# A change to a kernel

A Trainium2 kernel in raw Bass. Each change is traced through the code before it is run; then its result is given, and at the end why.

## The inputs

From the reference program:

~~~python
D_MODEL = 1024
BATCH = 1
SEQ = 1024
DEPTH = 1
DEC_BATCH = 8
DEC_SEQ = 4
PAST_LEN = 1024
PAGE_SIZE = 128
A_HEAD_DIM = 64
A_WIDTH = D_MODEL // 2
A_HEADS = A_WIDTH // A_HEAD_DIM
A_GROUPS = 2
A_HPG = A_HEADS // A_GROUPS
A_STATE = 64
A_CONV = 4
A_CONV_DIM = A_WIDTH + 2 * A_GROUPS * A_STATE
A_CHUNK = 128
B_CH = 16
B_WIDTH = D_MODEL // 2
B_GROUPS = B_WIDTH // B_CH
B_STATE = 64
C_HEAD_DIM = 64
C_WIDTH = D_MODEL // 2
C_HEADS = C_WIDTH // C_HEAD_DIM
C_KV_HEADS = 2
C_GQA = C_HEADS // C_KV_HEADS
C_KV_WIDTH = C_KV_HEADS * C_HEAD_DIM
WINDOW = 128
REL_BUCKETS = 32
REL_MAX_DIST = 128
D_FF = -(-8 * D_MODEL // (3 * 256)) * 256
N_BRANCH = 3
EPS = 1e-6
OFF_Z = 0
OFF_XBC = OFF_Z + A_WIDTH
OFF_DT = OFF_XBC + A_CONV_DIM
OFF_U = OFF_DT + A_HEADS
OFF_Q = OFF_U + B_WIDTH
OFF_K = OFF_Q + C_WIDTH
OFF_V = OFF_K + C_KV_WIDTH
OFF_GATE = OFF_V + C_KV_WIDTH
IN_COLS = OFF_GATE + N_BRANCH * D_MODEL
kernel_name = 'hybrid_ssd_s5_swa_step'
~~~

The reference program's inputs, by name, type and shape:

~~~text
x_prompt: float32 [1, 1024, 1024]
x_sample: float32 [8, 4, 1024]
state_ssd: float32 [1, 8, 8, 64, 64]
state_conv: float32 [1, 8, 3, 768]
state_s5_re: float32 [1, 8, 32, 64]
state_s5_im: float32 [1, 8, 32, 64]
cache_k: float32 [1, 8, 128, 2, 64]
cache_v: float32 [1, 8, 128, 2, 64]
norm1_w: float32 [1, 1024]
w_in: float32 [1, 1024, 5640]
conv_w: float32 [1, 4, 768]
conv_b: float32 [1, 768]
ssd_a_log: float32 [1, 8]
ssd_dt_bias: float32 [1, 8]
ssd_d: float32 [1, 8]
ssd_norm_w: float32 [1, 512]
s5_lam_re: float32 [1, 32, 64]
s5_lam_im: float32 [1, 32, 64]
s5_log_dt: float32 [1, 32]
s5_b_re: float32 [1, 32, 64, 16]
s5_b_im: float32 [1, 32, 64, 16]
s5_c_re: float32 [1, 32, 16, 64]
s5_c_im: float32 [1, 32, 16, 64]
s5_d: float32 [1, 32, 16]
s5_w_glu: float32 [1, 512, 1024]
attn_sinks: float32 [1, 8]
w_br_a: float32 [1, 512, 1024]
w_br_b: float32 [1, 512, 1024]
w_br_c: float32 [1, 512, 1024]
w_out: float32 [1, 1024, 1024]
norm2_w: float32 [1, 1024]
w_ffn_up: float32 [1, 1024, 5632]
w_ffn_down: float32 [1, 2816, 1024]
rel_bias: float32 [32, 8]
final_norm_w: float32 [1024]
~~~

## The kernel

This version passes the check below. Parts that the changes do not touch are left out, as marked.

~~~python
from contextlib import ExitStack
import math
import numpy as np
import concourse.bass as bass
from concourse import mybir
F32 = mybir.dt.float32
F32R = mybir.dt.float32r
BF16 = mybir.dt.bfloat16
ACT = mybir.ActivationFunctionType
ALU = mybir.AluOpType
AX = mybir.AxisListType
P = 128
D = 1024
SEQ = 1024
NSEQ, DSEQ = 8, 4
SMP = NSEQ * DSEQ
T = SEQ + SMP
KD = D // P
NBLK = SEQ // P
# ... lines 20 to 22 left out
HD = 64
# ... lines 24 to 26 left out
CHUNKS = [(0, 384), (384, 384), (768, T - 768)]
NEG = -1e30
NBUCKET = 32
FFN_PASSES = [6, 6, 5, 5]
# ... lines 31 to 34 left out
UNIT0, TILE0, TILE_END = {}, {}, []
_u = _m = 0
for _name, _n, _per in STAGES:
    UNIT0[_name], TILE0[_name] = _u, _m
# ... lines 39 to 42 left out
UNITS = _u
# ... lines 44 to 48 left out
def buckets(dist):
    n = np.maximum(dist, 0)
    exact = NBUCKET // 2
    nf = np.maximum(n, 1).astype(np.float32)
# ... lines 53 to 55 left out
PCOL = {}
# ... lines 57 to 96 left out
def build(nc, io):
    NG = 32
# ... lines 99 to 102 left out
    ps_all = top.enter_context(nc.psum_tensor("ps", [P, 8, 512], F32))
    acc = [ps_all[:, n, :] for n in range(3)]
    bank = [ps_all[:, n, :] for n in range(8)]
    def sb(stack, name, shape, dt=F32):
        return stack.enter_context(nc.sbuf_tensor(name, shape, dt))
    def sem(name):
        return top.enter_context(nc.semaphore(name))
    HH = sb(top, "HH", [P, KD, T], F32R)
    HL = sb(top, "HL", [P, KD, T], F32R)
    WRAW = sb(top, "WRAW", [P, 2, 1024])
    WH = sb(top, "WH", [P, 2, 1024], F32R)
    WL = sb(top, "WL", [P, 2, 1024], F32R)
    GT = sb(top, "GT", [P, T])
# ... lines 116 to 119 left out
    ZERO = sb(top, "ZERO", [P, 1])
    RC = sb(top, "RC", [P, NBLK + 1])
    def prm(name, a=0, n=None):
        at, width = PCOL[name]
        return PRM[:, at + a:at + (width if n is None else a + n)]
    IDENT = prm("ident")
# ... lines 126 to 171 left out
    PU = sb(p2, "PU", [P, 8, T])
    PX = sb(p2, "PX", [P, 12, T])
    pc = ExitStack()
    pdt = ExitStack()
    DTT = sb(pdt, "DTT", [P, 10, 9, 8])
# ... lines 177 to 215 left out
    VN = GT[0:DSEQ, 0:NSEQ * P]
# ... lines 217 to 223 left out
    p2.close()
    p5 = ExitStack()
    FH = sb(p5, "FH", [P, 6, T], F32R)
    FL = sb(p5, "FL", [P, 6, T], F32R)
    X1 = sb(p5, "X1", [P, KD, T])
    FS = sb(p5, "FS", [P, 3, 384])
# ... lines 230 to 236 stand in the diff
        return sem("dma_" + name)
    w_hi, et_half, vn_half = sem("w_high"), sem("exp_acum_half"), sem("v_new_half")
# ... lines 239 to 245 stand in the diff
    SFN = {}
    def SF(name):
        return SP_[:, SFN.setdefault(name, len(SFN)), :]
    def conv_finish(dve, stt, i):
        dve.wait_ge(th_ok, i + 1)
        stt(PX[:, i, :], TH[:, i % 2, :], 1.0, CV[:, i % 2, :], ALU.add, ALU.mult).then_inc(xbc_ok, 1)
    def softplus_and_cumsum(dve, do, sync, tt, ts, stt):
# ... lines 253 to 256 left out
        do(tt(f(0)[:, 0:8, :], bank[3][:, 0:64].rearrange("p (a b) -> p a b", b=8),
              bc(prm("dt_bias").unsqueeze(1), [P, 8, 8]), ALU.add))
        do(tt(f(0)[0:SMP, 8, :], bank[3][0:SMP, 64:72], prm("dt_bias")[0:SMP, :], ALU.add))
        sync()
        do(ts(f(1), f(0), -1.0, ALU.mult))
# ... lines 262 to 264 left out
        dve.sem_inc(dt_m, 1)
# ... lines 266 to 285 left out
        tt(f(6), f(5), bc(DTT[:, 9, 0, :].unsqueeze(1), [P, 9, 8]), ALU.mult).then_inc(ap_ok, 1)
    s_par, s_x = dma_sem("params"), [dma_sem(f"x{k}") for k in range(KD)]
    s_hot = dma_sem("bucket_selection")
    s_raw = [dma_sem(f"weights{i}") for i in range(2)]
    consts_ok, split_ok = sem("consts_ok"), sem("weights_split")
    acc_done = [sem(f"acc_done{n}") for n in range(3)]
    acc_free = [sem(f"acc_free{n}") for n in range(3)]
    sq_done, sq_used = sem("square_done"), sem("square_added")
    ns_done, rs_sq, rs_ok = sem("norm_sum_done"), sem("root_done"), sem("rstd_ready")
    hf_done, h_hi, h_lo = sem("h_full"), sem("h_high"), sem("h_low")
# ... lines 296 to 304 left out
    s_out = dma_sem("outputs")
# ... lines 306 to 323 left out
                                       sem("probs_ready"))
    tp_mm, pt_ok, pv_mm, yc_ok = sem("probs_transposed"), sem("pt_ready"), sem("pv_done"), sem("y_c_ready")
    s_ks, ks_ok, s_vc, vn_mm, vn_ok = (dma_sem("k_cache"), sem("k_all_ready"), dma_sem("v_cache"),
                                       sem("v_new_transposed"), sem("v_new_ready"))
    yh_hi, yh_lo = sem("y_high"), sem("y_low")
    s_gt = [dma_sem(f"gate_loaded{i}") for i in range(2)]
# ... lines 330 to 339 stand in the diff
    tscr = nc.dram_tensor("gate_scratch", (24, P, T), F32, kind="Internal").ap()
    def blk(a, n):
        return a[:, P * n:P * n + P]
    def as_steps(a, n0, nb):
        return a[:, 0:SEQ].rearrange("p (s n c) -> p n s c", s=SUB, c=CB)[:, n0:n0 + nb]
    def as_blocks(a, nb):
        return a[:, 0:nb * P].rearrange("p (n s c) -> p n s c", s=SUB, c=CB)
    def bc(a, shape):
        return a.broadcast_to(shape)
    def x_wait(eng, k):
        eng.wait_ge(s_x[k], 16)
    def ssd_wait(eng, k):
        eng.wait_ge(ya_ok, NBLK + 1)
    def x1_wait(stage):
        def wait(eng, k):
            for n in range(3):
                eng.wait_ge(acc_free[n], TILE0[stage] + k + 1)
        return wait
    NORMS = [
        dict(tiles=KD, width=D, src=lambda k: X0[:, k, :], source_ready=x_wait, sq=[SQ[:, 0, :], SQ[:, 1, :]], acc=ACC, root=RS, hf=HF,
# ... lines 360 to 371 stand in the diff
        for k in range(m["tiles"]):
            g = SQ_BASE[q] + k
            m["source_ready"](nc.scalar, k)
            if k >= 2:
                nc.scalar.wait_ge(sq_used, g - 1)
            nc.scalar.activation(m["sq"][k % 2][:], m["src"](k), ACT.Square).then_inc(sq_done, 1)
            if beside is not None:
                beside(k)
    def norm_roots_act(q):
        m = NORMS[q]
        nc.scalar.wait_ge(ns_done, q + 1)
        for rows, c0, c1 in ((P, 0, NBLK), (SMP, NBLK, NBLK + 1)):
            nc.scalar.activation(RC[0:rows, c0:c1], bank[3][0:rows, c0:c1], ACT.Sqrt, bias=prm("eps")[0:rows],
                                 scale=1.0 / m["width"]).then_inc(rs_sq, 1)
        for n, (c0, w) in enumerate(CHUNKS):
            nc.scalar.wait_ge(rs_all, 3 * q + n + 1)
            nc.scalar.copy(m["root"][:, c0:c0 + w], bank[3 + n][:, 0:w]).then_inc(rs_ok, 1)
    def norm_add_dve(q, k):
        m, dve = NORMS[q], nc.vector
        g = SQ_BASE[q] + k
        dve.wait_ge(sq_done, g + 1)
        if k == 0:
            dve.tensor_copy(m["acc"][:], m["sq"][0][:]).then_inc(sq_used, 1)
        else:
            dve.wait_ge(sq_used, g)
            dve.tensor_tensor(m["acc"][:], m["acc"][:], m["sq"][k % 2][:], ALU.add).then_inc(sq_used, 1)
    def norm_sum_dve(q, first=0):
        m, dve = NORMS[q], nc.vector
        for k in range(first, m["tiles"]):
            norm_add_dve(q, k)
# ... lines 402 to 407 stand in the diff
        for j in range(NBLK + 1):
            w = P if j < NBLK else SMP
            last = nc.tensor.matmul(bank[3][0:w, j:j + 1], m["acc"][:, P * j:P * j + w], prm("ones", 0, 1), start=True,
                                    stop=True)
        last.then_inc(ns_done, 1)
        nc.tensor.wait_ge(rc_ok, 2 * q + 2)
        for j in range(NBLK + 1):
            w = P if j < NBLK else SMP
            last = nc.tensor.matmul(bank[3 + j // 3][:, P * (j % 3):P * (j % 3) + w], bc(RC[0:w, j:j + 1], [w, P]),
                                    IDENT[0:w, 0:w], start=True, stop=True)
            if j % 3 == 2:
                last.then_inc(rs_all, 1)
    def pool_low(q, i):
        return q == 2 and i % 3 == 1
    def low_wait(eng, q, i):
        by_pool = sum(pool_low(q, x) for x in range(i + 1))
# ... lines 424 to 454 stand in the diff
            if beside is not None:
                beside(i)
    def y_dst(j):
        return PX[:, j, :] if j < 4 else PU[:, j - 4, :]
    ATTN_STEPS = [*range(NBLK), None, *range(NBLK, 2 * NBLK)]
    NSTEP = len(ATTN_STEPS)
# ... lines 461 to 467 stand in the diff
        sp.dma_start(PRM[:], io["params"]).then_inc(s_par, 16)
        for k in range(KD):
            sp.dma_start(X0[:, k, :], io["x"][k]).then_inc(s_x[k], 16)
        for u in range(2):
            sp.dma_start(WRAW[:, u, :], io["w"][u]).then_inc(s_raw[u], 16)
        sp.dma_start(HOT[:], io["hot"]).then_inc(s_hot, 16)
        sp.dma_start(RTAB[:], io["rtab"]).then_inc(s_hot, 16)
        sp.dma_start(BC[:], io["bc"]).then_inc(s_bc, 16)
        sp.dma_start(S0[:], io["s0"]).then_inc(s_bc, 16)
        def weights(i, u, slot):
            sp.wait_ge(split_ok, u - 1)
            sp.dma_start(WRAW[:, slot, :], io["w"][bass.ds(u, 1)].rearrange("a p n -> (a p) n")).then_inc(s_raw[slot], 16)
        with sp.Fori(1, UNITS // 2) as i:
            for slot in range(2):
# ... lines 482 to 487 stand in the diff
        nc.gpsimd.memset(ZERO[:], 0.0).then_inc(consts_ok, 1)
        pool.wait_ge(s_par, 16)
        nc.gpsimd.tensor_copy(IDB[:], IDENT).then_inc(consts_ok, 1)
        nc.gpsimd.tensor_copy(MASKB[:], prm("mask")).then_inc(consts_ok, 1)
        nc.gpsimd.tensor_copy(MASKSB[:], prm("mask_s")[0:SMP, :]).then_inc(consts_ok, 1)
        pool.wait_ge(consts_ok, 4)
        def split(slot, loaded, lows_before, tiles_done):
            pool.wait_ge(s_raw[slot], loaded)
            if tiles_done is not None:
                pool.wait_ge(acc_done[2], tiles_done)
            nc.gpsimd.tensor_tensor(WH[:, slot, :], WRAW[:, slot, :], bc(ZERO[:, 0:1], [P, 1024]),
                                    ALU.add).then_inc(w_hi, 1)
            pool.wait_ge(w_hi, lows_before + 1)
            nc.gpsimd.tensor_tensor(WL[:, slot, :], WRAW[:, slot, :], WH[:, slot, :].bitcast(F32),
                                    ALU.subtract).then_inc(split_ok, 1)
        def norm_lows():
            for i in range(3 * KD):
                if pool_low(2, i):
                    n, k = divmod(i, KD)
                    c0, w = CHUNKS[n]
# ... lines 508 to 520 stand in the diff
                with pool.Fori(0, pairs) as i:
                    for s in range(2):
                        v = u + s
                        split(v % 2, i * 16 + 16 * (v // 2 + 1), i * 2 + v, i * (2 * d) + need[v])
                u += 2 * pairs
# ... lines 526 to 540 stand in the diff
        fences = [0]
        def fence(inst):
            fence_set(inst)
            fence_wait()
        def fence_set(inst):
            inst.then_inc(row_tile, 1)
            fences[0] += 1
        def fence_wait():
            pe.wait_ge(row_tile, fences[0])
        def tile(no, slot, koff, nk, RH, RL, kbase=0, before=None, chunks=range(3)):
            for n in chunks:
                c0, w = CHUNKS[n]
                if not (isinstance(no, int) and no == 0):
                    pe.wait_ge(acc_free[n], no)
# ... lines 555 to 561 stand in the diff
            pe.wait_ge(split_ok, u + 1)
            for args, kw in tiles:
                tile(args[0], slot, *args[1:], **kw)
        def gate(g, chunks=range(3)):
            u = (UNIT0["gates1"] + g) if g < 12 else (UNIT0["gates2"] + g - 12)
            no = (TILE0["gates1"] + g) if g < 12 else (TILE0["gates2"] + g - 12)
            unit(u, u % 2, [((no, 0, KD, HH, HL), dict(chunks=chunks))])
        def simple_loop(name, pairs, nk, RH, RL, skip=0, kbase=0, before=None):
            u0, t0 = UNIT0[name] + skip, TILE0[name] + skip
            with pe.Fori(0, pairs) as i:
                for s in range(2):
                    unit(i * 2 + (u0 + s), (u0 + s) % 2, [((i * 2 + (t0 + s), 0, nk, RH, RL, kbase), dict(before=before))])
        def first_unit(name, before, pairs=4, nk=KD, RH=HH, RL=HL):
            for s in range(2):
# ... lines 576 to 581 stand in the diff
            for n, (c0, w) in enumerate(CHUNKS):
                if no > 0:
                    pe.wait_ge(acc_free[n], no)
                for k in range(KD):
# ... lines 586 to 592 stand in the diff
        norm_sum_pe(0)
        pe.wait_ge(s_hot, 32)
        for i in range(18):
            half, q = divmod(i, 9)
            if i >= 2:
                pe.wait_ge(bias_ev, i - 1)
            r = 64 * half
            nc.tensor.matmul(bank[6 + i % 2][r:r + 8, 0:BSTEP], RTAB[r:r + NBUCKET + 1, :],
                             HOT[r:r + NBUCKET + 1, q * BSTEP:(q + 1) * BSTEP], start=True, stop=True).then_inc(bias_mm, 1)
        for j in range(4):
            unit(j, j % 2, [((j, 0, KD, HH, HL),
                             dict(before=(lambda n, k: pe.wait_ge(h_lo, 8 * n + k + 1)) if j == 0 else None))])
        pe.wait_ge(w_ok, 1)
        pe.wait_ge(bias_ev, 18)
        for pr in range(NP):
            for part, wt in ((0, W_re), (1, W_im)):
                last = nc.tensor.matmul(bank[7][:, pr * 32:(pr + 1) * 32], wt[:, pr, :],
                                        CDG[:, part, pr, :, :].rearrange("p e h -> p (e h)"),
# ... lines 611 to 684 left out
        def dt_rows():
            for n in range(3):
                pe.wait_ge(acc_free[n], TILE0["proj"] + 7)
            for n in range(NBLK):
                nc.tensor.transpose(bank[3][:, n * 8:n * 8 + 8], blk(DTF[0:8, :], n), IDENT[0:8, 0:8])
            nc.tensor.transpose(bank[3][0:SMP, 64:72], DTF[0:8, SEQ:T], IDENT[0:8, 0:8]).then_inc(dt_tr, 1)
# ... lines 691 to 706 left out
        def ssd_chunk(n):
            smp = n == NBLK
            rows = SMP if smp else P
# ... lines 710 to 716 left out
            nc.tensor.transpose(bank[4][0:rows, 0:P], cols(PX[:, 4, :]), IDENT).then_inc(tr_mm, 1)
# ... lines 718 to 768 left out
            else:
                gate(21, [0])
                for b in range(NSEQ):
                    if b % 4 == 0:
                        pe.wait_ge(btm_ok, b // 4 + 1)
                    if b >= 2:
                        pe.wait_ge(h_ok, NBLK + b)
# ... lines 776 to 810 left out
        pe.wait_ge(h_ok, NBLK + 1 + NSEQ)
        norm_sum_pe(1)
        gate(22)
        pe.wait_ge(rs_ok, 6)
        scores(0)
        gate(23)
        pe.wait_ge(ye_ok, NBLK + 1)
# ... lines 818 to 824 left out
        def branch(t, chunks):
# ... lines 826 to 829 left out
            if t % 2 == 0 and chunks[0] == 0:
                pe.wait_ge(split_ok, u + 1)
# ... lines 832 to 851 left out
        def pv(p):
# ... lines 853 to 867 left out
            n, kv = divmod(a, 2)
            vt = PX[:, 7, 0:SEQ].rearrange("p (n d) -> p n d", n=NBLK)
# ... lines 870 to 873 left out
        for p in range(NSTEP):
# ... lines 875 to 877 left out
            if t is not None and p < NSTEP - 1:
                branch(t, [0, 1])
            transposed_probs(p)
            if t is not None and p < NSTEP - 1:
                branch(t, [2])
            pv(p)
# ... lines 884 to 891 stand in the diff
                first_pair("up0", lambda n, k: low_wait(pe, 2, 8 * n + k))
# ... lines 893 to 901 stand in the diff
        def out_dma(dst, src):
            act.dma_start(dst, src).then_inc(s_out, 16)
            outs[0] += 1
        def outs_landed():
            act.wait_ge(s_out, 16 * outs[0])
        def evict(no, dst):
            for n, (c0, w) in enumerate(CHUNKS):
                act.wait_ge(acc_done[n], no + 1)
                nc.scalar.copy(dst[:, c0:c0 + w], acc[n][:, 0:w]).then_inc(acc_free[n], 1)
        def evicted(no):
            for n in range(3):
                act.wait_ge(acc_free[n], no + 1)
        def gate(g):
            no = (TILE0["gates1"] + g) if g < 12 else (TILE0["gates2"] + g - 12)
            if g >= 1:
                act.wait_ge(s_gst, 16 * g)
            for n, (c0, w) in enumerate(CHUNKS):
                act.wait_ge(acc_done[n], no + 1)
                nc.scalar.activation(GT[:, c0:c0 + w], acc[n][:, 0:w], ACT.Tanh, scale=0.5).then_inc(acc_free[n], 1)
            evicted(no)
            act.dma_start(tscr[g], GT[:]).then_inc(s_gst, 16)
        act.wait_ge(s_par, 16)
        nc.scalar.activation(SF("step"), prm("log_dt"), ACT.Exp).then_inc(step_ok, 1)
# ... lines 925 to 937 left out
        norm_split_act(0, beside=bias_row)
        act.wait_ge(h_lo, 24)
# ... lines 940 to 943 left out
        for j in range(4):
            for n, (c0, w) in enumerate(CHUNKS):
                nb = min(w // P, NBLK - c0 // P)
                act.wait_ge(acc_done[n], j + 1)
# ... lines 948 to 950 left out
                last.then_inc(acc_free[n], 1)
# ... lines 952 to 958 left out
        for t in range(DSEQ):
            src = bass.AP(tensor=uscr.tensor, offset=SEQ + t * NSEQ, ap=[[T, 16], [16 * T, NG], [1, NSEQ]])
            act.dma_start(U[t * 16:(t + 1) * 16, :, CH + 1:YC], src).then_inc(s_uld, 16)
            act.dma_start(U[(t + 4) * 16:(t + 5) * 16, :, YC:UC], src).then_inc(s_uld, 16)
# ... lines 963 to 1005 left out
        for i in range(4):
            no = TILE0["glu"] + 2 * i
            for n, (c0, w) in enumerate(CHUNKS):
                act.wait_ge(acc_done[n], no + 1)
                nc.scalar.activation(GLT[:, n, 0:w], acc[n][:, 0:w], ACT.Sigmoid).then_inc(acc_free[n], 1)
        evicted(TILE0["proj"] - 1)
        act.dma_start(SCV[:], io["scv"]).then_inc(s_scv, 16)
        nc.scalar.activation(DTT[:, 9, 0, :], prm("a_log"), ACT.Exp).then_inc(ea_ok, 1)
# ... lines 1014 to 1034 left out
        act.dma_start(H0[:], io["h0"]).then_inc(s_h0, 16)
        for n in range(NBLK + 1):
            smp = n == NBLK
            rows = SMP if smp else P
# ... lines 1039 to 1041 left out
            nc.scalar.copy(BT[0:rows, :], bank[4][0:rows, 0:P]).then_inc(bt_ok, 1)
# ... lines 1043 to 1051 left out
            act.sem_inc(et_ok, 1)
# ... lines 1053 to 1056 left out
            for h in range(8):
                dst = LS[:, 0, h, :] if smp else L[:, h, :]
                last = nc.scalar.activation(dst, bank[5 + h // 4][0:rows, (h % 4) * rows:(h % 4 + 1) * rows], ACT.Exp,
                                            bias=DTT[0:rows, 7, n, h:h + 1])
# ... lines 1061 to 1068 left out
        act.wait_ge(h_ok, NBLK + 1 + NSEQ)
# ... lines 1070 to 1100 left out
        def y_high(q):
            for j in range(4):
                src = [PU[:, j, :], PX[:, j, :], PU[:, 4 + j, :]][q]
                nc.scalar.copy(HH[:, (4, 0, 4)[q] + j, :], src).then_inc(yh_hi, 1)
        def load_gate(t):
            q, j = divmod(t, 8)
            if t >= 2:
                act.wait_ge(acc_free[2], TILE0["branch"] + t - 1)
# ... lines 1109 to 1131 left out
        act.wait_ge(acc_done[2], TILE_END[UNIT0["branch"] - 1])
# ... lines 1133 to 1139 left out
        act.sem_inc(vn_ok, 1)
# ... lines 1141 to 1144 left out
        act.dma_start(KS[:, :, 0:P], io["ks"]).then_inc(s_ks, 16)
        act.dma_start(VC[:], io["vc"]).then_inc(s_vc, 16)
        for p in range(NSTEP):
# ... lines 1148 to 1155 left out
            if ATTN_STEPS[p] is None:
                out_dma(io["kns"], KS[:, :, DSEQ:P + DSEQ])
                out_dma(io["vns"][P - DSEQ:P], VN.rearrange("p (s d) -> p s d", s=NSEQ))
                out_dma(io["vns"][0:P - DSEQ], VC[DSEQ:P, :, :])
# ... lines 1160 to 1163 left out
        def x_again(k):
            act.dma_start(X1[:, k, :], io["x"][k]).then_inc(s_x[k], 16)
        for t in range(17, 24):
            load_gate(t)
            if t in (17, 19, 21):
                x_again((t - 17) // 2)
        act.wait_ge(acc_done[2], TILE0["out"])
        act.wait_ge(mix_ok, 72)
        for n, (c0, w) in enumerate(CHUNKS):
            for k in range(KD):
# ... lines 1174 to 1181 stand in the diff
            t0 = TILE0[f"up{p}"]
            for f in range(nf):
                no = t0 + 2 * f
                for n, (c0, w) in enumerate(CHUNKS):
                    act.wait_ge(acc_done[n], no + 1)
                    nc.scalar.activation(FS[:, n, 0:w], acc[n][:, 0:w], ACT.Silu).then_inc(acc_free[n], 1)
                if f == 0 and p > 0:
                    act.wait_ge(acc_done[2], t0)
                for n, (c0, w) in enumerate(CHUNKS):
                    act.wait_ge(acc_free[n], no + 2)
# ... lines 1192 to 1207 stand in the diff
        def do(ins):
            ins.then_inc(chain, 1)
            count[0] += 1
        def sync():
            dve.wait_ge(chain, count[0])
        def tt(out, a, b, op=ALU.mult):
            return nc.vector.tensor_tensor(out, a, b, op)
        def ts(out, a, s1, op0, s2=None, op1=None):
            if op1 is None:
                return nc.vector.tensor_scalar(out, a, s1, None, op0)
            return nc.vector.tensor_scalar(out, a, s1, s2, op0, op1)
        def stt(out, a, s, b, op0=ALU.mult, op1=ALU.mult):
            return nc.vector.scalar_tensor_tensor(out=out, in0=a, scalar=s, in1=b, op0=op0, op1=op1)
# ... lines 1221 to 1254 left out
        dve.sem_inc(red_ok, 1)
# ... lines 1256 to 1261 left out
        def unit(re, im):
            do(tt(t4[0], re, re))
            do(tt(t4[1], im, im))
            sync()
            do(tt(t4[0], t4[0], t4[1], ALU.add))
            sync()
            do(ts(t4[0], t4[0], -0.5, ALU.mult, 1.5, ALU.add))
            sync()
            do(tt(re, re, t4[0]))
            do(tt(im, im, t4[0]))
            sync()
# ... lines 1273 to 1330 left out
        dve.sem_inc(w_ok, 1)
# ... lines 1332 to 1334 left out
        def sq(o_re, o_im, re, im):
# ... lines 1336 to 1347 left out
        dve.sem_inc(off_ok, 1)
# ... lines 1349 to 1482 left out
        for n in range(NBLK + 1):
            smp = n == NBLK
            rows = SMP if smp else P
# ... lines 1486 to 1495 left out
            if smp:
                tt(cdf[:, 0:4 * SMP].rearrange("p (k q) -> p k q", k=4), etf[:, 0:4 * SMP].rearrange("p (k q) -> p k q", k=4),
                   bc(c.unsqueeze(1), [P, 4, SMP])).then_inc(cd_ok, 1)
            else:
                tt(CD[:], ET[:], bc(c.unsqueeze(1), [P, 4, P])).then_inc(cd_ok, 1)
# ... lines 1501 to 1510 left out
            tt(XD[0:rows].rearrange("p (h d) -> p h d", d=HD), XS[0:rows].rearrange("p (h d) -> p h d", d=HD),
               bc(DE[0:rows, :].unsqueeze(2), [rows, 8, HD])).then_inc(xd_ok, 1)
# ... lines 1513 to 1521 left out
            dve.sem_inc(mm_ok, 1)
# ... lines 1523 to 1545 left out
        for half in range(2):
            if half == 1:
                dve.wait_ge(ss_mm, NBLK + 4)
            else:
                dve.wait_ge(bt_ok, NBLK + 1)
            tt(BTM, bc(BT[0:SMP, :].unsqueeze(1), [SMP, 4, P]),
               bc(prm("seqmask", 4 * half, 4)[0:SMP, :].unsqueeze(2), [SMP, 4, P])).then_inc(btm_ok, 1)
            for b in range(4 * half, 4 * half + 4):
# ... lines 1554 to 1556 left out
                dve.wait_ge(ss_mm, NBLK + b + 1)
# ... lines 1558 to 1560 left out
        dve.wait_ge(rs_ok, 6)
        for k in range(4):
            stt(PX[:, k, :], PX[:, k, :], prm("ssd_norm", k, 1), ZR[:], ALU.mult, ALU.mult).then_inc(yn_ok, 1)
        dve.wait_ge(s_bias[1], 8 * 16)
        def maxima(p):
            a = ATTN_STEPS[p]
            smp, first = a is None, a is not None and a < 2
# ... lines 1568 to 1591 left out
            dve.sem_inc(sb_rd, 1)
# ... lines 1593 to 1601 left out
            dve.sem_inc(sm_ok, 1)
        def probs(p):
# ... lines 1604 to 1611 left out
            tt(z, z, bc(m[:, 5, :].unsqueeze(2), [P, 4, w])).then_inc(p_ok, 1)
        def y_low(q):
            for j in range(4):
                src = [PU[:, j, :], PX[:, j, :], PU[:, 4 + j, :]][q]
                k = (4, 0, 4)[q] + j
                dve.wait_ge(yh_hi, 4 * q + j + 1)
                tt(HL[:, k, :], src, HH[:, k, :].bitcast(F32), ALU.subtract).then_inc(yh_lo, 1)
        mt = [0]
        def mix(t):
# ... lines 1621 to 1623 left out
            for n, (c0, w) in enumerate(CHUNKS):
                dve.wait_ge(acc_done[n], no + 1)
# ... lines 1626 to 1628 left out
                stt(half, GTB[:, t % 2, c0:c0 + w], 1.0, acc[n][:, 0:w], ALU.add, ALU.mult).then_inc(acc_free[n], 1)
                dve.wait_ge(acc_free[n], no + 1)
                dst = y_dst(j)[:, c0:c0 + w]
                if q == 0:
                    ts(dst, half, 0.5, ALU.mult).then_inc(mix_ok, 1)
                else:
                    dve.wait_ge(mix_ok, mt[0])
                    stt(dst, half, 0.5, dst, ALU.mult, ALU.add).then_inc(mix_ok, 1)
# ... lines 1637 to 1651 left out
        for p in range(NSTEP):
# ... lines 1653 to 1661 left out
            if branch_at(p) is not None and p < NSTEP - 1:
# ... lines 1663 to 1666 left out
            mix(t)
        i = 0
        for n, (c0, w) in enumerate(CHUNKS):
            for k in range(KD):
                i += 1
                dve.wait_ge(mx_hi, i)
# ... lines 1673 to 1679 stand in the diff
                for n, (c0, w) in enumerate(CHUNKS):
                    dve.wait_ge(acc_done[n], no + 1)
                    tt(X1[:, k, c0:c0 + w], X1[:, k, c0:c0 + w], acc[n][:, 0:w], ALU.add).then_inc(acc_free[n], 1)
# ... lines 1683 to 1690 stand in the diff
            t0 = TILE0[f"up{p}"]
            for f in range(nf):
                no = t0 + 2 * f
                for n, (c0, w) in enumerate(CHUNKS):
                    dve.wait_ge(acc_done[n], no + 2)
                    dve.wait_ge(acc_free[n], no + 1)
                    if ff > 0:
                        dve.wait_ge(f_lo, 3 * ff - 2 + n)
                    tt(FM[:, n, 0:w], FS[:, n, 0:w], acc_of(no + 1, n)[:, 0:w]).then_inc(acc_free[n], 1)
                for n, (c0, w) in enumerate(CHUNKS):
                    dve.wait_ge(f_hi, 3 * ff + n + 1)
# ... lines 1702 to 1711 stand in the diff
    import concourse.bacc as _bacc
    from concourse.bass_utils import run_bass_kernel_spmd as _run
    a = {k: _np.asarray(v) for k, v in inputs.items()}
    f32 = _np.float32
    def cols(x):
        p = x["p"].reshape(NBLK, CB, SUB, -1).transpose(0, 2, 1, 3).reshape(SEQ, -1)
        s = x["s"].reshape(NSEQ, DSEQ, -1).transpose(1, 0, 2).reshape(SMP, -1)
# ... lines 1719 to 1722 left out
    def tiles(w, c0, n):
# ... lines 1724 to 1739 left out
    down = tiles(a["w_ffn_down"][0], 0, KD)
# ... lines 1741 to 1760 left out
    def rows(v):
# ... lines 1762 to 1776 left out
    def pairs(v):
# ... lines 1778 to 1797 left out
    outs = {"y": (KD, P, T), "ssd_p": (P, 4, HD), "conv_p": (P, 6, 3), "conv_s": (P, 6, 24), "s5p": (P, 2, 16),
# ... lines 1799 to 1801 left out
    io, arrays = {}, {}
    for name, v in ins.items():
        arrays["in_" + name] = _np.ascontiguousarray(v, dtype=f32)
        io[name] = nc.dram_tensor("in_" + name, v.shape, F32, kind="ExternalInput").ap()
    for name, shape in outs.items():
        io[name] = nc.dram_tensor("out_" + name, shape, F32, kind="ExternalOutput").ap()
# ... lines 1808 to 1826 left out
~~~

## The check

Each version is built for the chip and then run in the instruction-level simulator with its race detector on. The run must end, and the outputs must be finite and agree with the reference within bounds. A version can fail by a data race, a semaphore race, a deadlock, NaN or inf, wrong values, a read of memory that it has not written, or a refusal by the build. The simulator fills memory that was never written with NaN and refuses most reads of bytes that still belong to an earlier tile.

## Change 1, to the kernel above

~~~diff
--- before.py
+++ after.py
@@ -230,7 +230,6 @@
     FM = sb(p5, "FM", [P, 3, 384])
     SQ5 = sb(p5, "SQ5", [P, T])
     AC5 = sb(p5, "AC5", [P, T])
-    RS5 = sb(p5, "RS5", [P, T])
     HF5 = [FS[:, n, :] for n in range(3)] + [FM[:, n, :] for n in range(3)]
     p5.close()
     def dma_sem(name):
@@ -239,7 +238,7 @@
     kt_ok = sem("kt_ready")
     red_pre, conv_last, yn_ok = sem("s5_angle_clamped"), sem("conv_last_tap"), sem("y_a_normed")
     bsscr = nc.dram_tensor("bias_s_scratch", (8, BW_S), F32, kind="Internal").ap()
-    N_OUT_TOTAL = 11 + KD
+    N_OUT_TOTAL = 11 + 3 * KD
     LF = L[0:SMP, :, :].rearrange("p a b -> p (a b)")
     LS = LF[:, 0:512].rearrange("p (i h q) -> p i h q", i=2, h=8)
     BTM = LF[:, 512:1024].rearrange("p (b d) -> p b d", b=4)
@@ -330,10 +329,12 @@
     mix_ok, mx_hi, mx_lo, s_x1 = sem("mix_added"), sem("mix_high"), sem("mix_low"), dma_sem("x_again")
     f_hi, f_lo = sem("ffn_high"), sem("ffn_low")
     y_ok = sem("y_final")
-    y_pool, y_act = sem("y_by_pool"), sem("y_by_scalar")
     h_lo_pool = sem("h_low_by_pool")
     rc_ok, rs_all = sem("rstd_by_token"), sem("rstd_spread")
     chain, row_tile = sem("dve_chain"), sem("row_tile_done")
+    cn_sq, cn_add, cn_sum = sem("late_square_done"), sem("late_square_added"), sem("chunk_sum_done")
+    cn_root, cn_rc, cn_rs = sem("chunk_root_done"), sem("chunk_rstd"), sem("chunk_rstd_spread")
+    cn_used = sem("chunk_rstd_used")
     uscr = nc.dram_tensor("u_scratch", (512, T), F32, kind="Internal").ap()
     gscr = nc.dram_tensor("gelu_scratch", (512, T), F32, kind="Internal").ap()
     bscr = nc.dram_tensor("bias_scratch", (8, BW), F32, kind="Internal").ap()
@@ -360,12 +361,13 @@
              weight="norm1"),
         dict(tiles=4, width=512, src=lambda k: PX[:, k, :], source_ready=ssd_wait, sq=[ZQ, ZR], acc=ZA, root=ZR,
              hf=None, weight="ssd_norm"),
-        dict(tiles=KD, width=D, src=lambda k: X1[:, k, :], source_ready=x1_wait("out"), sq=[SQ5, GT], acc=AC5, root=RS5, hf=HF5,
-             weight="norm2"),
-        dict(tiles=KD, width=D, src=lambda k: X1[:, k, :], source_ready=x1_wait("down3"), sq=[SQ5, GT], acc=AC5, root=RS5, hf=None,
-             weight="normf"),
+        dict(tiles=6, width=D, src=lambda k: X1[:, k, :], source_ready=x1_wait("out"), sq=[SQ5, GT], acc=AC5, hf=HF5,
+             weight="norm2", stage="out"),
+        dict(tiles=6, width=D, src=lambda k: X1[:, k, :], source_ready=x1_wait("down3"), sq=[SQ5, GT], acc=AC5, hf=None,
+             weight="normf", stage="down3"),
     ]
-    SQ_BASE = [0, 8, 12, 20]
+    SQ_BASE = [0, 8, 12, 18]
+    LATE = (6, 7)
     HF_BASE = {0: 0, 2: 24}
     def norm_squares_act(q, beside=None):
         m = NORMS[q]
@@ -402,6 +404,66 @@
         dve.wait_ge(rs_sq, 2 * q + 2)
         for rows, c0, c1 in ((P, 0, NBLK), (SMP, NBLK, NBLK + 1)):
             dve.reciprocal(RC[0:rows, c0:c1], RC[0:rows, c0:c1]).then_inc(rc_ok, 1)
+    def chunk_blocks(n):
+        return range(3 * n, 3 * n + 3)
+    def chunk_sums_at(n):
+        return bank[7 - n % 2][:, 496 + 4 * n:500 + 4 * n]
+    def chunk_spread_at(n):
+        return bank[6 + n % 2]
+    def chunk_squares_act(q, n):
+        m = NORMS[q]
+        c0, w = CHUNKS[n]
+        t0 = TILE0[m["stage"]]
+        for k in LATE:
+            nc.scalar.wait_ge(acc_free[n], t0 + k + 1)
+            if n == 0:
+                nc.scalar.wait_ge(sq_used, SQ_BASE[q] + k - 1)
+            nc.scalar.activation(m["sq"][k % 2][:, c0:c0 + w], X1[:, k, c0:c0 + w], ACT.Square).then_inc(cn_sq, 1)
+    def chunk_root_act(q, n):
+        nc.scalar.wait_ge(cn_sum, 3 * (q - 2) + n + 1)
+        parts = [(P, 3 * n, 3 * n + 3)] if n < 2 else [(P, 6, 8), (SMP, 8, 9)]
+        for rows, a, b in parts:
+            nc.scalar.activation(RC[0:rows, a:b], chunk_sums_at(n)[0:rows, a - 3 * n:b - 3 * n], ACT.Sqrt,
+                                 bias=prm("eps")[0:rows], scale=1.0 / D).then_inc(cn_root, 1)
+    def chunk_add_dve(q, n):
+        m, dve = NORMS[q], nc.vector
+        c0, w = CHUNKS[n]
+        t0 = TILE0[m["stage"]]
+        for k in LATE:
+            dve.wait_ge(acc_done[n], t0 + k + 1)
+            dve.tensor_tensor(X1[:, k, c0:c0 + w], X1[:, k, c0:c0 + w], acc_of(t0 + k, n)[:, 0:w],
+                              ALU.add).then_inc(acc_free[n], 1)
+        for i, k in enumerate(LATE):
+            b = 6 * (q - 2) + 2 * n + i
+            dve.wait_ge(cn_sq, b + 1)
+            if i == 0:
+                dve.wait_ge(sq_used, SQ_BASE[q] + 6)
+            else:
+                dve.wait_ge(cn_add, b)
+            dve.tensor_tensor(m["acc"][:, c0:c0 + w], m["acc"][:, c0:c0 + w], m["sq"][k % 2][:, c0:c0 + w],
+                              ALU.add).then_inc(cn_add, 1)
+    def chunk_recip_dve(q, n):
+        dve = nc.vector
+        dve.wait_ge(cn_root, 4 * (q - 2) + (n + 1 if n < 2 else 4))
+        parts = [(P, 3 * n, 3 * n + 3)] if n < 2 else [(P, 6, 8), (SMP, 8, 9)]
+        for rows, a, b in parts:
+            dve.reciprocal(RC[0:rows, a:b], RC[0:rows, a:b]).then_inc(cn_rc, 1)
+    def chunk_sums_pe(q, n):
+        nc.tensor.wait_ge(cn_add, 6 * (q - 2) + 2 * n + 2)
+        for j in chunk_blocks(n):
+            w = P if j < NBLK else SMP
+            last = nc.tensor.matmul(chunk_sums_at(n)[0:w, j - 3 * n:j - 3 * n + 1], NORMS[q]["acc"][:, P * j:P * j + w],
+                                    prm("ones", 0, 1), start=True, stop=True)
+        last.then_inc(cn_sum, 1)
+    def chunk_spread_pe(q, n):
+        nc.tensor.wait_ge(cn_rc, 4 * (q - 2) + (n + 1 if n < 2 else 4))
+        if n == 2:
+            nc.tensor.wait_ge(cn_used, 2 * (q - 2) + 1)
+        for j in chunk_blocks(n):
+            w = P if j < NBLK else SMP
+            last = nc.tensor.matmul(chunk_spread_at(n)[:, P * (j % 3):P * (j % 3) + w], bc(RC[0:w, j:j + 1], [w, P]),
+                                    IDENT[0:w, 0:w], start=True, stop=True)
+        last.then_inc(cn_rs, 1)
     def norm_sum_pe(q):
         m = NORMS[q]
         nc.tensor.wait_ge(sq_used, SQ_BASE[q] + m["tiles"])
@@ -424,31 +486,39 @@
         eng.wait_ge(h_lo, HF_BASE[q] + i + 1 - by_pool)
         if by_pool:
             eng.wait_ge(h_lo_pool, by_pool)
-    def norm_split_dve(q):
+    def norm_low_dve(q, i):
         m, dve, b = NORMS[q], nc.vector, HF_BASE[q]
-        steps = [(n, k) for n in range(3) for k in range(KD)]
+        if pool_low(q, i):
+            return
+        n, k = divmod(i, KD)
+        c0, w = CHUNKS[n]
+        dve.wait_ge(h_hi, b + i + 1)
+        dve.tensor_tensor(HL[:, k, c0:c0 + w], m["hf"][i % len(m["hf"])][:, 0:w], HH[:, k, c0:c0 + w].bitcast(F32),
+                          ALU.subtract).then_inc(h_lo, 1)
+    def norm_split_dve(q, i0=0, i1=3 * KD):
+        m, dve = NORMS[q], nc.vector
         slots = len(m["hf"])
-        def low(i):
-            if pool_low(q, i):
-                return
-            n, k = steps[i]
+        for i in range(i0, i1):
+            n, k = divmod(i, KD)
             c0, w = CHUNKS[n]
-            dve.wait_ge(h_hi, b + i + 1)
-            dve.tensor_tensor(HL[:, k, c0:c0 + w], m["hf"][i % slots][:, 0:w], HH[:, k, c0:c0 + w].bitcast(F32),
-                              ALU.subtract).then_inc(h_lo, 1)
-        for i, (n, k) in enumerate(steps):
-            c0, w = CHUNKS[n]
-            dve.wait_ge(rs_ok, 3 * q + n + 1)
+            if q == 2:
+                dve.wait_ge(cn_rs, n + 1)
+                root = chunk_spread_at(n)[:, 0:w]
+            else:
+                dve.wait_ge(rs_ok, 3 * q + n + 1)
+                root = m["root"][:, c0:c0 + w]
             if i >= slots:
                 low_wait(dve, q, i - slots)
             dve.scalar_tensor_tensor(m["hf"][i % slots][:, 0:w], m["src"](k)[:, c0:c0 + w], prm(m["weight"], k, 1),
-                                     m["root"][:, c0:c0 + w], ALU.mult, ALU.mult).then_inc(hf_done, 1)
+                                     root, ALU.mult, ALU.mult).then_inc(hf_done, 1)
             if i >= 1:
-                low(i - 1)
-        low(len(steps) - 1)
-    def norm_split_act(q, beside=None):
+                norm_low_dve(q, i - 1)
+        if i1 == 3 * KD:
+            norm_low_dve(q, i1 - 1)
+    def norm_split_act(q, beside=None, i0=0, i1=3 * KD):
         m, b = NORMS[q], HF_BASE[q]
-        for i, (n, k) in enumerate([(n, k) for n in range(3) for k in range(KD)]):
+        for i in range(i0, i1):
+            n, k = divmod(i, KD)
             c0, w = CHUNKS[n]
             nc.scalar.wait_ge(hf_done, b + i + 1)
             nc.scalar.copy(HH[:, k, c0:c0 + w], m["hf"][i % len(m["hf"])][:, 0:w]).then_inc(h_hi, 1)
@@ -461,7 +531,12 @@
     def branch_at(p):
         return p - 1 if p >= 1 else None
     def acc_of(no, n):
-        return bank[3 + n] if no == TILE0["up0"] + 1 else acc[n]
+        return bank[3 + n] if no in (TILE0["up0"] + 1, TILE0["out"] + 7, TILE0["down3"] + 7) else acc[n]
+    def high_low(u):
+        if u in (UNIT0["up0"], UNIT0["up0"] + 1):
+            f = 4 + u - UNIT0["up0"]
+            return FH[:, f, 0:1024], FL[:, f, 0:1024]
+        return WH[:, u % 2, :], WL[:, u % 2, :]
     block = top.enter_context(nc.Block())
     @block.sync
     def _(sp):
@@ -482,6 +557,10 @@
                 weights(i, i * 2 + slot, slot)
         sp.wait_ge(split_ok, UNITS - 2)
         sp.dma_start(WRAW[:, 0, :], io["w"][UNITS - 1]).then_inc(s_raw[0], 16)
+        for n, (c0, w) in enumerate(CHUNKS):
+            for k in range(0, KD, 2):
+                sp.wait_ge(y_ok, KD * n + k + 1)
+                sp.dma_start(io["y"][k][:, c0:c0 + w], X1[:, k, c0:c0 + w]).then_inc(s_out, 16)
         sp.wait_ge(s_out, 16 * N_OUT_TOTAL)
     @block.gpsimd
     def _(pool):
@@ -508,13 +587,29 @@
                     pool.wait_ge(h_hi, HF_BASE[2] + i + 1)
                     nc.gpsimd.tensor_tensor(HL[:, k, c0:c0 + w], HF5[i % 6][:, 0:w], HH[:, k, c0:c0 + w].bitcast(F32),
                                             ALU.subtract).then_inc(h_lo_pool, 1)
+        def split_apart(u):
+            wh, wl = high_low(u)
+            pool.wait_ge(s_raw[u % 2], 16 * (u // 2 + 1))
+            pool.wait_ge(mx_lo, 3 * KD)
+            nc.gpsimd.tensor_tensor(wh, WRAW[:, u % 2, :], bc(ZERO[:, 0:1], [P, 1024]), ALU.add).then_inc(w_hi, 1)
+            pool.wait_ge(w_hi, u + 1)
+            nc.gpsimd.tensor_tensor(wl, WRAW[:, u % 2, :], wh.bitcast(F32), ALU.subtract).then_inc(split_ok, 1)
         u = 0
         while u < UNITS:
             need = [None if v < 2 else TILE_END[v - 2] for v in range(UNITS)]
+            apart = (UNIT0["up0"], UNIT0["up0"] + 1)
+            for v in apart:
+                need[v + 2] = need[v]
+            if u in apart:
+                split_apart(u)
+                u += 1
+                if u == UNIT0["up0"] + 2:
+                    norm_lows()
+                continue
             e = u + 1
             if u >= 2 and u + 1 < UNITS:
                 d = need[u + 1] - need[u]
-                while e < UNITS and e != UNIT0["up0"] + 2 and need[e] - need[e - 1] == d:
+                while e < UNITS and e not in apart and need[e] - need[e - 1] == d:
                     e += 1
             pairs = (e - u) // 2
             if pairs >= 2:
@@ -526,15 +621,13 @@
             else:
                 split(u % 2, 16 * (u // 2 + 1), u, need[u])
                 u += 1
-            if u == UNIT0["up0"] + 2:
-                norm_lows()
-        pool.wait_ge(rs_ok, 12)
-        for k in (KD - 2, KD - 1):
-            nc.gpsimd.tensor_tensor(X1[:, k, :], X1[:, k, :], RS5[:], ALU.mult).then_inc(y_pool, 1)
     @block.tensor
     def _(pe):
-        def mm3(out, k, slot, rh, rl, start, stop):
-            wh, wl = WH[:, slot, k * P:(k + 1) * P], WL[:, slot, k * P:(k + 1) * P]
+        def mm3(out, k, slot, rh, rl, start, stop, apart=None):
+            if apart is None:
+                wh, wl = WH[:, slot, k * P:(k + 1) * P], WL[:, slot, k * P:(k + 1) * P]
+            else:
+                wh, wl = (a[:, k * P:(k + 1) * P] for a in high_low(apart))
             nc.tensor.matmul(out, wh, rl, start=start, stop=False)
             nc.tensor.matmul(out, wl, rh, start=False, stop=False)
             return nc.tensor.matmul(out, wh, rh, start=False, stop=stop)
@@ -555,7 +648,7 @@
                 for k in range(nk):
                     if before is not None:
                         before(n, k)
-                    last = mm3(acc[n][:, 0:w], koff + k, slot, RH[:, kbase + k, c0:c0 + w], RL[:, kbase + k, c0:c0 + w],
+                    last = mm3((acc_of(no, n) if isinstance(no, int) else acc[n])[:, 0:w], koff + k, slot, RH[:, kbase + k, c0:c0 + w], RL[:, kbase + k, c0:c0 + w],
                                k == 0, k == nk - 1)
                 last.then_inc(acc_done[n], 1)
         def unit(u, slot, tiles):
@@ -576,6 +669,18 @@
                 u, no = UNIT0[name] + s, TILE0[name] + s
                 unit(u, u % 2, [((no, 0, nk, RH, RL), dict(before=before if s == 0 else None))])
             simple_loop(name, pairs - 1, nk, RH, RL, skip=2)
+        def last_pair(name, q, nk=KD, RH=HH, RL=HL):
+            u, no = UNIT0[name] + 6, TILE0[name] + 6
+            def part(s, chunks):
+                unit(u + s, (u + s) % 2, [((no + s, 0, nk, RH, RL), dict(chunks=chunks))])
+            part(0, [0, 1])
+            part(1, [0, 1])
+            chunk_sums_pe(q, 0)
+            part(0, [2])
+            chunk_spread_pe(q, 0)
+            chunk_sums_pe(q, 1)
+            part(1, [2])
+            chunk_spread_pe(q, 1)
         def first_pair(name, before):
             u, no = UNIT0[name], TILE0[name]
             pe.wait_ge(split_ok, u + 2)
@@ -586,7 +691,11 @@
                     before(n, k)
                     for s in range(2):
                         last = mm3(acc_of(no + s, n)[:, 0:w], k, (u + s) % 2, HH[:, k, c0:c0 + w], HL[:, k, c0:c0 + w],
-                                   k == 0, k == KD - 1)
+                                   k == 0, k == KD - 1, apart=u + s)
+                    if (n, k) == (0, 4):
+                        chunk_sums_pe(2, 2)
+                    if (n, k) == (1, 1):
+                        chunk_spread_pe(2, 2)
                         if k == KD - 1:
                             last.then_inc(acc_done[n], 1)
         pe.wait_ge(s_par, 16)
@@ -884,8 +993,8 @@
         branch(NSTEP - 2, [0, 1, 2])
         for t in range(16, 24):
             branch(t, [0, 1, 2])
-        first_unit("out", lambda n, k: pe.wait_ge(mx_lo, 8 * n + k + 1))
-        norm_sum_pe(2)
+        first_unit("out", lambda n, k: pe.wait_ge(mx_lo, 8 * n + k + 1), pairs=3)
+        last_pair("out", 2)
         ff = 0
         for p, nf in enumerate(FFN_PASSES):
             if p == 0:
@@ -893,9 +1002,14 @@
                 simple_loop("up0", nf - 1, KD, HH, HL, skip=2)
             else:
                 simple_loop(f"up{p}", nf, KD, HH, HL)
-            first_unit(f"down{p}", lambda n, k: pe.wait_ge(f_lo, 3 * (ff + k) + n + 1), nk=nf, RH=FH, RL=FL)
+            final = p == len(FFN_PASSES) - 1
+            first_unit(f"down{p}", lambda n, k: pe.wait_ge(f_lo, 3 * (ff + k) + n + 1), nk=nf, RH=FH, RL=FL,
+                       pairs=3 if final else 4)
+            if final:
+                last_pair(f"down{p}", 3, nf, FH, FL)
             ff += nf
-        norm_sum_pe(3)
+        chunk_sums_pe(3, 2)
+        chunk_spread_pe(3, 2)
     @block.scalar
     def _(act):
         outs = [0]
@@ -1174,8 +1288,15 @@
                 nc.scalar.copy(HH[:, k, c0:c0 + w], y_dst(k)[:, c0:c0 + w]).then_inc(mx_hi, 1)
             x_again(3 + n)
         norm_squares_act(2, beside=lambda k: x_again(6 + k) if k < 2 else None)
-        norm_roots_act(2)
-        norm_split_act(2)
+        chunk_squares_act(2, 0)
+        chunk_squares_act(2, 1)
+        chunk_root_act(2, 0)
+        chunk_root_act(2, 1)
+        norm_split_act(2, i1=3)
+        chunk_squares_act(2, 2)
+        norm_split_act(2, i0=3, i1=8)
+        chunk_root_act(2, 2)
+        norm_split_act(2, i0=8)
         low_wait(act, 2, 3 * KD - 1)
         ff = 0
         for p, nf in enumerate(FFN_PASSES):
@@ -1192,16 +1313,17 @@
                     nc.scalar.copy(FH[:, f, c0:c0 + w], FM[:, n, 0:w]).then_inc(f_hi, 1)
             ff += nf
         norm_squares_act(3)
-        norm_roots_act(3)
-        for i, k in enumerate([0, 1, KD - 2, 2, 3, KD - 1, 4, 5]):
-            if k < KD - 2:
-                act.wait_ge(y_ok, k + 1)
-            else:
-                act.wait_ge(y_pool, k - KD + 3)
-                nc.scalar.activation(X1[:, k, :], X1[:, k, :], ACT.Copy, scale=prm("normf", k, 1)).then_inc(y_act, 1)
-                act.wait_ge(y_act, k - KD + 3)
-            out_dma(io["y"][k], X1[:, k, :])
-        assert outs[0] == N_OUT_TOTAL
+        chunk_squares_act(3, 0)
+        chunk_squares_act(3, 1)
+        chunk_root_act(3, 0)
+        chunk_root_act(3, 1)
+        chunk_squares_act(3, 2)
+        chunk_root_act(3, 2)
+        for n, (c0, w) in enumerate(CHUNKS):
+            for k in range(1, KD, 2):
+                act.wait_ge(y_ok, KD * n + k + 1)
+                out_dma(io["y"][k][:, c0:c0 + w], X1[:, k, c0:c0 + w])
+        assert outs[0] + 3 * KD // 2 == N_OUT_TOTAL
     @block.vector
     def _(dve):
         count = [0]
@@ -1673,7 +1795,7 @@
                 tt(HL[:, k, c0:c0 + w], y_dst(k)[:, c0:c0 + w], HH[:, k, c0:c0 + w].bitcast(F32),
                    ALU.subtract).then_inc(mx_lo, 1)
         def add_to_x1(stage, norm=None):
-            for k in range(KD):
+            for k in range(KD if norm is None else LATE[0]):
                 no = TILE0[stage] + k
                 if stage == "out":
                     dve.wait_ge(s_x[k], 32)
@@ -1683,8 +1805,20 @@
                 if norm is not None and k >= 1:
                     norm_add_dve(norm, k - 1)
         add_to_x1("out", norm=2)
-        norm_sum_dve(2, first=KD - 1)
-        norm_split_dve(2)
+        norm_add_dve(2, LATE[0] - 1)
+        for k in LATE:
+            dve.wait_ge(s_x[k], 32)
+        chunk_add_dve(2, 0)
+        chunk_add_dve(2, 1)
+        chunk_recip_dve(2, 0)
+        chunk_recip_dve(2, 1)
+        norm_split_dve(2, 0, 3)
+        chunk_add_dve(2, 2)
+        norm_split_dve(2, 3, 8)
+        dve.wait_ge(hf_done, HF_BASE[2] + 8)
+        dve.sem_inc(cn_used, 1)
+        chunk_recip_dve(2, 2)
+        norm_split_dve(2, 8)
         low_wait(dve, 2, 3 * KD - 1)
         ff = 0
         for p, nf in enumerate(FFN_PASSES):
@@ -1702,10 +1836,24 @@
                     tt(FL[:, f, c0:c0 + w], FM[:, n, 0:w], FH[:, f, c0:c0 + w].bitcast(F32), ALU.subtract).then_inc(f_lo, 1)
                 ff += 1
             add_to_x1(f"down{p}", norm=3 if p == len(FFN_PASSES) - 1 else None)
-        norm_sum_dve(3, first=KD - 1)
-        dve.wait_ge(rs_ok, 12)
-        for k in range(KD - 2):
-            stt(X1[:, k, :], X1[:, k, :], prm("normf", k, 1), RS5[:], ALU.mult, ALU.mult).then_inc(y_ok, 1)
+        norm_add_dve(3, LATE[0] - 1)
+        chunk_add_dve(3, 0)
+        chunk_add_dve(3, 1)
+        chunk_recip_dve(3, 0)
+        chunk_recip_dve(3, 1)
+        def final_rows(n):
+            c0, w = CHUNKS[n]
+            dve.wait_ge(cn_rs, 3 + n + 1)
+            for k in range(KD):
+                stt(X1[:, k, c0:c0 + w], X1[:, k, c0:c0 + w], prm("normf", k, 1), chunk_spread_at(n)[:, 0:w],
+                    ALU.mult, ALU.mult).then_inc(y_ok, 1)
+        final_rows(0)
+        dve.wait_ge(y_ok, KD)
+        dve.sem_inc(cn_used, 2)
+        chunk_add_dve(3, 2)
+        chunk_recip_dve(3, 2)
+        final_rows(1)
+        final_rows(2)
     top.close()
 def kernel(**inputs):
     import numpy as _np
~~~

### Trace

**1. The hunks in order.**
- RS5 goes. N_OUT_TOTAL goes from 19 to 35. y_pool and y_act go; seven cn_ semaphores come.
- NORMS 2 and 3 take tiles=6 and lose root. SQ_BASE becomes [0, 8, 12, 18]. LATE = (6, 7).
- New chunk_* helpers work on RC, X1, AC5, SQ5/GT and banks 6 and 7 (sums at columns 496 to 507, spread at 0 to 383).
- norm_split_dve and norm_split_act take ranges. For q == 2 the root is read from PSUM.
- acc_of puts tiles out+7 and down3+7 in banks 3 to 5. high_low puts up0 units 0 and 1 in FH/FL rows 4 and 5.
- Sync stores even y tiles by chunk. Pool gains split_apart and changed `need` values, and loses its final multiply.
- mm3 gains `apart`. tile uses acc_of. last_pair is new. first_pair gets two inserted calls.
- The PE, ACT and DVE main streams are reordered to match.

**2. Output count.** Sync issues 3 chunks × 4 even k = 12 stores. ACT issues 12 more, so outs[0] ends at 11 + 12 = 23, and 23 + 12 = 35 = 11 + 24. The assertion and the final wait `16 * N_OUT_TOTAL` agree.

**3. Squares and sums for q = 2.** Tiles 0 to 5 bring sq_used to 12 + 6 = 18. ACT square k = 6 waits for 12 + 5 = 17, which covers the add of k = 4, the last reader of SQ5. Square k = 7 waits for 18, which covers k = 5 in GT. DVE add b = 0 waits for cn_sq 1 and sq_used 18; add b = 1 waits for cn_sq 2 and cn_add 1. PE sums wait for cn_add 2, 4 and 6. For q = 3 these become 8, 10 and 12. Counts agree.

**4. Can banks 6 and 7 collide?** Sums 0 go to bank 7, and ACT's root 0 reads them there. Spread 0 writes bank 6. PE then writes sums 1 in bank 6, and matmuls start and complete in program order. DVE first reads spread 0 in norm_split_dve(2, 0, 3), after chunk_recip_dve(2, 1) has waited for cn_root 2, so ACT has left bank 6 by then. Spread 1 writes bank 7 after cn_rc 2. Sums 2 write bank 7 after cn_add 6. DVE reads bank 7 only from i = 8 on, after cn_root 4. Spread 2 writes bank 6 after cn_used 1, which follows `dve.wait_ge(hf_done, HF_BASE[2] + 8)`. The Trainium skill's PSUM page asks for a guard by bank × quadrant, and these waits supply one. Closed.

**5. New operands.** `scalar_tensor_tensor` for q = 2 takes X1 (SBUF), a [P, 1] scalar in SBUF, and the spread in PSUM: one PSUM tensor input, which is legal on VectorE. ACT Sqrt reads PSUM and writes SBUF. FH[:, f, 0:1024] fits in T = 1056.

**6. last_pair("out").** Part 0 on chunks 0 and 1 fills banks 0 and 1 (tile out+6). Part 1 waits for acc_free[0] ≥ out+7, which DVE raises at k = 6 of chunk_add_dve(2, 0). It then writes bank 3. DVE finishes chunk 0, using ACT's two squares, and goes on to chunk 1, whose k = 6 add releases PE's chunk 1 of part 1. PE then does sums 0. The three parties advance in turn. Chunk 2 comes last in each unit, so acc_done[2] still marks the end of each WH slot's use.

**7. Pool.** split_apart(u) waits for s_raw and mx_lo 24, then w_hi u + 1. need[up0+2] = TILE_END[out+6] and need[up0+3] = TILE_END[out+7], the true last users of WH slots 1 and 0. The next difference is 3 rather than 1 (need[up0+4] = TILE_END[up0+2] against TILE_END[out+7]), so no Fori run mixes them. Whether every earlier tenant of the bytes under FH/FL rows 4 and 5 is finished at mx_lo 24 depends on allocations left out, so this stays open. The y_dst data there is finished, since the low halves have been computed by then.

**8. first_pair: where does acc_done go?** The new text, by indentation, is
`for s in range(2):` at 20 spaces, with `last = mm3(...)` at 24;
`if (n, k) == (0, 4):` at 20, with `chunk_sums_pe(2, 2)` at 24;
`if (n, k) == (1, 1):` at 20, with `chunk_spread_pe(2, 2)` at 24, then the unchanged `if k == KD - 1:` at 24 and `last.then_inc(acc_done[n], 1)` at 28.
The unchanged pair of lines used to be in the body of `for s in range(2)`. The inserted lines end that loop, so the pair now belongs to `if (n, k) == (1, 1)`. Is it ever reached with k = 7?
- (0, 0): neither branch.
- (0, 4): sums only.
- (0, 7): neither branch, no increment.
- (1, 1): spread, then the test 1 == 7 is false.
- (1, 7) and (2, 7): neither branch.
No trip increments acc_done. Formerly each n got two increments, one per s. The Python is still syntactically valid, so the build does not object.

**9. Do the other calls in first_pair progress?** At (0, 4) PE waits for cn_add 6. DVE reaches chunk_add_dve(2, 2) after split steps 0 to 2, and ACT squares chunk 2 after its copies 0 to 2, so this is met. At (1, 1) PE needs low 9, which DVE writes at i = 10 from spread 1, then cn_rc 4 and cn_used 1; all are reachable. The lows of chunk 2 need cn_rs 3, raised at (1, 1). PE finishes first_pair.

**10. Following the missing increments.** Let t0 = TILE0["up0"]. After "out", acc_done[n] = t0 and acc_free[n] = t0 for each n. After first_pair acc_done[n] is still t0.
- ACT, p = 0, f = 0: `act.wait_ge(acc_done[n], no + 1)` with no = t0 needs t0 + 1. It blocks before the Silu that would raise acc_free[0].
- DVE: `dve.wait_ge(acc_done[n], no + 2)` needs t0 + 2. It blocks too.
- PE: simple_loop("up0", 5, ..., skip=2) begins with tile t0 + 2, whose `pe.wait_ge(acc_free[n], no)` needs acc_free[0] ≥ t0 + 2. Only the blocked ACT and DVE instructions could supply those two increments.
- Pool reaches up0+4, which needs acc_done[2] = t0 + 3, and blocks. Sync then lacks split_ok.
No other instruction increments acc_done, since PE's next one lies beyond its blocked wait. The cycle is closed on every schedule.

**11. Tail.** final_rows(0) reads bank 6, and cn_used goes up by 2 to 3, the value `2 * (3 - 2) + 1` that spread 2 needs. The down3 counts mirror step 3. None of this is reached.

**12. Weighing.** The orderings in steps 3 to 6 close by named waits before the hang point. The only open item ahead of it is the unseen overlay under FH/FL in step 7, a possibility resting on left-out lines. The lost acc_done increments of step 8 are certain and stop PE, ACT, DVE and Pool at the start of the FFN. The forecast is a deadlock.

Verdict before the run: it deadlocks (chance of passing: 2 in 100).

### Result

The version deadlocked.

~~~text
DeadlockException: Deadlock detected!
simulate(): machine quiescent with 53 timeline(s) still parked — deadlock:
  core 0 I-12346: parked on SemWait { wait: SyncWait { sync_type: semaphore, id: 121, ant_name: Some("acc_done0"), wait_mode: sem_ge_imm, wait_value: Some(87), wait_reg: None }, receive_overhead_ns: 11 }
  core 0 I-13019: parked on SemWait { wait: SyncWait { sync_type: semaphore, id: 120, ant_name: Some("weights_split"), wait_mode: sem_ge_reg, wait_value: None, wait_reg: Some("SP_tmp_72") }, receive_overhead_ns: 0 }
  core 0 I-350: parked on SemWait { wait: SyncWait { sync_type: semaphore, id: 123, ant_name: Some("acc_done2"), wait_mode: sem_ge_reg, wait_value: None, wait_reg: Some("Pool_tmp_347") }, receive_overhead_ns: 35 }
  core 0 I-6219: parked on SemWait { wait: SyncWait { sync_type: semaphore, id: 124, ant_name: Some("acc_free0"), wait_mode: sem_ge_reg, wait_value: None, wait_reg: Some("PE_tmp_6216") }, receive_overhead_ns: 29 }
[cut]
~~~

## Trying a fix

Steps 8 and 10 found this. `acc_done0` at 87 is DVE's immediate FFN wait; the register waits on `acc_done2`, `acc_free0` and `weights_split` are Pool's, PE's and SP's. The message is cut. Restore two increments per chunk inside `for s in range(2)`, keeping both chunk calls after it.

~~~diff
--- before.py
+++ after.py
@@ -693,10 +693,10 @@
                         last = mm3(acc_of(no + s, n)[:, 0:w], k, (u + s) % 2, HH[:, k, c0:c0 + w], HL[:, k, c0:c0 + w],
                                    k == 0, k == KD - 1, apart=u + s)
+                        if k == KD - 1:
+                            last.then_inc(acc_done[n], 1)
                     if (n, k) == (0, 4):
                         chunk_sums_pe(2, 2)
                     if (n, k) == (1, 1):
                         chunk_spread_pe(2, 2)
-                        if k == KD - 1:
-                            last.then_inc(acc_done[n], 1)
         pe.wait_ge(s_par, 16)
         norm_sum_pe(0)
~~~

At k = 7 each s now raises `acc_done[n]`, so every chunk gains two and the FFN waits are met. The chunk calls still fall at (0, 4) and (1, 1), outside open groups' banks. The FFN and tail now run for the first time: their cn_ counts, bank 6 and 7 guards and `cn_used` 3 agree on paper. The unseen tenants under FH/FL rows 4 and 5 remain the main risk, judged small beside the certain cure. Chance of passing: 84 in 100.

The patched version passed the check.

The run confirms that two increments per chunk release the FFN waits, and that the `cn_` counts, the guards on banks 6 and 7 and the tail agree in the simulator; the patched version was not run on a chip. The patch cures the fault and gives up nothing of the change, since both chunk calls stay at (0, 4) and (1, 1). The printed code shows no other loop with this slip.

## Why change 1 failed

A wait for a count needs the increments that make up that count; this rule comes from the code. Before the change, the pair of lines closed the body of `for s in range(2)`, where k does reach `KD - 1`, so each s raised `acc_done[n]`. A chip would hang too (not run): the Trainium skill's page on debugging hangs names unsatisfiable semaphore waits as a cause.

The trace in hindsight. The forecast was right, by the right cause. Step 8 decided it and step 10 carried it to the parked engines; both hold, as does the need of low 9 in step 9. The overlay doubt of step 7 rests on left-out allocations. The patched version keeps those FH/FL rows and its simulator run shows no fault there, which says nothing about a chip. The tail in step 11 was not reached in the failing run; the patched version runs it and passes.

To carry over. When a diff inserts an `if` block just above unchanged lines at the end of a nested loop, re-read which block now owns those lines, and count the semaphore increments per trip against the waits that follow.
